# A change to a kernel

A Trainium2 kernel in Tile. Each change is traced through the code before it is run; then its result is given, and at the end why.

## The inputs

From the reference program:

~~~python
D_MODEL = 1024
BATCH = 1
SEQ = 256
DEPTH = 2
GRID_W = 64
CTX_LEN = 256
EPS = 1e-6
MIX_W = D_MODEL
S5_W = D_MODEL // 4
S5_GROUP = 16
S5_GROUPS = S5_W // S5_GROUP
S5_STATE = 64
MLA_V = 64
MLA_W = D_MODEL // 2
MLA_HEADS = MLA_W // MLA_V
MLA_NOPE = 64
MLA_ROPE = 32
MLA_Q_RANK = 384
MLA_KV_RANK = 256
MLA_SCALE = 1.0 / math.sqrt(MLA_NOPE + MLA_ROPE)
ROPE_BASE = 10000.0
Q_BLOCK = 128
HY_W = D_MODEL // 4
HY_ORDER = 2
HY_POS_EMB = 33
HY_FILTER_W = 64
HY_MIN_DECAY = math.log(1e-2) / 1.5
HY_MAX_DECAY = math.log(1e-2) / 0.3
P_IN = S5_W + MLA_Q_RANK + MLA_KV_RANK + MLA_ROPE + 3 * HY_W
MOE_GROUPS = 4
MOE_PER_GROUP = 8
MOE_EXPERTS = MOE_GROUPS * MOE_PER_GROUP
MOE_TOP_K = 2
MOE_HIDDEN = 512
MOE_BLOCK = 256
kernel_name = 'hybrid_s5_mla_hyena_hmoe_diffusion'
~~~

The reference program's inputs, by name, type and shape:

~~~text
x: float32 [1, 256, 1024]
c: float32 [1, 1024]
ctx: float32 [1, 256, 1024]
c_ctx: float32 [1024]
ada_w: float32 [2, 1024, 6144]
ada_b: float32 [2, 6144]
norm1_g: float32 [2, 1024]
norm2_g: float32 [2, 1024]
w_in: float32 [2, 1024, 1696]
s5_lambda_re: float32 [2, 2, 16, 64]
s5_lambda_im: float32 [2, 2, 16, 64]
s5_log_dt: float32 [2, 2, 16]
s5_b_re: float32 [2, 2, 16, 64, 16]
s5_b_im: float32 [2, 2, 16, 64, 16]
s5_c_re: float32 [2, 2, 16, 16, 64]
s5_c_im: float32 [2, 2, 16, 16, 64]
s5_d: float32 [2, 256]
s5_glu_w: float32 [2, 256, 256]
mla_q_norm_g: float32 [2, 384]
mla_kv_norm_g: float32 [2, 256]
mla_w_uq: float32 [2, 384, 768]
mla_w_ukv: float32 [2, 256, 1024]
hy_short_w: float32 [2, 3, 768]
hy_short_b: float32 [2, 768]
hy_f_w1: float32 [2, 33, 64]
hy_f_b1: float32 [2, 64]
hy_f_w2: float32 [2, 64, 64]
hy_f_b2: float32 [2, 64]
hy_f_w3: float32 [2, 64, 1024]
hy_f_b3: float32 [2, 1024]
hy_f_freq: float32 [2, 2, 64]
hy_bias: float32 [2, 2, 256]
mix_norm_g: float32 [2, 1024]
w_out: float32 [2, 1024, 1024]
moe_w_group: float32 [2, 1024, 4]
moe_w_expert: float32 [2, 1024, 32]
moe_w1: float32 [2, 32, 1024, 512]
moe_w3: float32 [2, 32, 1024, 512]
moe_w2: float32 [2, 32, 512, 1024]
final_g: float32 [1024]
~~~

## The kernel

This version passes the check below. Parts that the changes do not touch are left out, as marked.

~~~python
import math
from contextlib import ExitStack
import numpy as np
import concourse.bass as bass
import concourse.tile as tile
from concourse import mybir
F32 = mybir.dt.float32
F32R = mybir.dt.float32r
BF = mybir.dt.bfloat16
I32 = mybir.dt.int32
AF = mybir.ActivationFunctionType
OP = mybir.AluOpType
AX = mybir.AxisListType
D = 1024
NT = 512
NS = 256
KD = 8
EPS = 1e-6
HEADS = 8
SCALE = 1.0 / math.sqrt(96.0)
NE = 32
CAP = 64
MAGIC = 12582912.0
INV2PI = 1.0 / (2.0 * math.pi)
C1 = 6.28125
C2 = 2.0 * math.pi - 6.28125
PI_CLIP = 3.1415925
BIG = 1.0e30
CP_ADAB, CP_N1, CP_N2, CP_QG, CP_KVG, CP_MIX, CP_SW, CP_SB, CP_D = 0, 48, 56, 64, 67, 69, 77, 95, 101
CP_W = 105
def seg(s):
    return slice(s * NS, (s + 1) * NS)
def build(tc, A, dbg=None):
    nc = tc.nc
    dbg = dbg or {}
    ctx = ExitStack()
    cpool = ctx.enter_context(tc.tile_pool(name="cpool", bufs=1))
    wpool = ctx.enter_context(tc.tile_pool(name="wpool", bufs=5))
    ps = ctx.enter_context(tc.tile_pool(name="ps", bufs=8, space=bass.MemoryType.PSUM))
    cnt = [0]
    def uid(n):
        cnt[0] += 1
        return f"{n}_{cnt[0]}"
    def dump(name, ap):
        if name in dbg:
            nc.sync.dma_start(dbg[name], ap)
    def cons(shape, dt=F32, tag=None):
        t = uid(tag or "c")
        return cpool.tile(shape, dt, name=t, tag=t)
    def bank(p=128, n=512, dt=F32):
        return ps.tile([p, n], dt, name=uid("b"), tag="ps")
    def wpage():
        return wpool.tile([128, 1024], F32, name=uid("w"), tag="st")
    def load(src, p=128, pool=None):
        t = pool.tile([128, 1024], F32, name=uid("w"), tag="mw", bufs=15) if pool else wpage()
        n = 1
        for s in src.shape[1:]:
            n *= s
        flat = src
        if len(src.shape) == 3:
            flat = src.rearrange("p a b -> p (a b)")
        nc.sync.dma_start(t[:p, :n], flat)
        return t
    def act(out, in_, f, **kw):
        nc.scalar.activation(out, in_, f, **kw)
    ident = cons([128, 128], tag="ident")
    nc.sync.dma_start(ident, A["ident"])
    sel = cons([128, 2], tag="sel")
    nc.sync.dma_start(sel, A["sel"])
    xT = cons([128, KD, NT], tag="xT")
    nc.sync.dma_start(xT, A["xT"])
    cT = cons([128, KD, 2], tag="cT")
    nc.sync.dma_start(cT, A["cT"])
    ones = cons([128, 128], tag="ones")
    nc.vector.memset(ones, 1.0)
    epsT = cons([128, 1], tag="eps")
    nc.vector.memset(epsT, EPS)
    hpi = cons([128, 1], tag="hpi")
    nc.vector.memset(hpi, math.pi / 2)
    cact = cons([128, KD, 32], tag="cact")
    nc.vector.memset(cact, 0.0)
    act(cact[:, :, 0:2], cT, AF.Silu)
    iotaN = cons([128, NT], tag="iotaN")
    nc.gpsimd.iota(iotaN, pattern=[[1, NT]], base=0, channel_multiplier=0, allow_small_or_imprecise_dtypes=True)
    triu = cons([128, 128], BF, tag="triu")
    trf = cons([128, 128], tag="trf")
    nc.sync.dma_start(trf, A["triu"])
    nc.vector.tensor_copy(triu, trf)
    onesb = cons([128, 128], BF, tag="onesb")
    nc.vector.memset(onesb, 1.0)
    desc = cons([128, 8], tag="desc")
    nc.sync.dma_start(desc, A["desc"])
    tokid = cons([128, 4], tag="tokid")
    nc.sync.dma_start(tokid, A["tokid"])
    chps, mods, A1s, A2s = [], [], [], []
    for i in range(2):
        chp = cons([128, CP_W], tag="chp")
        nc.sync.dma_start(chp, A["chpack"][i])
        chps.append(chp)
        mods.append(cons([128, 48, 2], tag="mod"))
        A1s.append(cons([128, KD, 2], tag="A1"))
        A2s.append(cons([128, KD, 2], tag="A2"))
    def ada_part(i, part):
        b = [bank(), bank()]
        for k in range(KD):
            w = load(A["adaw"][i, part, k])
            q = k % 4
            for h in range(2):
                nc.tensor.matmul(b[h][32 * q:32 * q + 32, :], cact[:, k, :], w[:, h * 512:(h + 1) * 512],
                                 start=(k < 4), stop=(k >= 4), tile_position=(0, 32 * q))
        s = cpool.tile([128, 2, 512], F32, name=uid("adas"), tag="adas")
        act(s[:, 0], b[0], AF.Copy)
        nc.vector.tensor_copy(s[:, 1], b[1])
        o = bank()
        for c in range(KD):
            nc.tensor.matmul(o[:, 2 * c:2 * c + 2], s[:, c // 4, (c % 4) * 128:(c % 4 + 1) * 128], sel,
                             start=True, stop=True)
        m = mods[i][:, part * 8:part * 8 + 8, :]
        nc.vector.tensor_add(m, o[:, 0:16].rearrange("p (a b) -> p a b", b=2),
                             chps[i][:, CP_ADAB + part * 8:CP_ADAB + part * 8 + 8, None].to_broadcast([128, 8, 2]))
        if part in (1, 4):
            t = (A1s if part == 1 else A2s)[i]
            g = chps[i][:, (CP_N1 if part == 1 else CP_N2):][:, 0:8, None].to_broadcast([128, 8, 2])
            nc.vector.scalar_tensor_tensor(t, m, 1.0, g, op0=OP.add, op1=OP.mult)
    def rstd_of(pool, tiles, nch, n=NT):
        b = bank(n=n)
        for j, t in enumerate(tiles):
            sq = pool(512)[:, 0:n]
            act(sq, t, AF.Square)
            nc.tensor.matmul(b, ones, sq, start=(j == 0), stop=(j == len(tiles) - 1))
        r = pool(512)[:, 0:n]
        act(r, b, AF.Sqrt, scale=1.0 / nch, bias=epsT)
        nc.vector.reciprocal(r, r)
        return r
    def modulate(pool, dst, rstd, As, shift, s0):
        for k in range(KD):
            modulate_k(dst[k], k, rstd, As, shift, s0)
    def modulate_k(dst, k, rstd, As, shift, s0):
        o = s0 * NS
        for s in range(s0, 2):
            d = dst[:, s * NS - o:(s + 1) * NS - o]
            nc.vector.scalar_tensor_tensor(d, xT[:, k, seg(s)], As[:, k, s:s + 1],
                                           rstd[:, s * NS - o:(s + 1) * NS - o], op0=OP.mult, op1=OP.mult)
            act(d, d, AF.Identity, bias=shift[:, k, s:s + 1])
    def sin_reduced(pool, x, shape):
        k = pool.tile(shape, F32, name=uid("rk"), tag="rk", bufs=2)
        nc.vector.tensor_scalar(k, x, INV2PI, MAGIC, op0=OP.mult, op1=OP.add)
        nc.vector.tensor_scalar(k, k, MAGIC, None, op0=OP.subtract)
        nc.vector.scalar_tensor_tensor(x, k, -C1, x, op0=OP.mult, op1=OP.add)
        nc.vector.scalar_tensor_tensor(x, k, -C2, x, op0=OP.mult, op1=OP.add)
        nc.vector.tensor_scalar(x, x, PI_CLIP, -PI_CLIP, op0=OP.min, op1=OP.max)
    def mixer(i):
        chp, mod, A1, A2 = chps[i], mods[i], A1s[i], A2s[i]
        s0 = i
        mctx = ExitStack()
        mx = mctx.enter_context(tc.tile_pool(name=f"mx{i}", bufs=23))
        sm = mctx.enter_context(tc.tile_pool(name=f"sm{i}", bufs=1))
        def page(n=1024):
            if n <= 512:
                return mx.tile([128, n], F32, name=uid("hp"), tag="hp", bufs=23)
            return mx.tile([128, n], F32, name=uid("pg"), tag="pg")
        def small(shape, tag=None, dt=F32, bufs=1):
            t = tag or uid("s")
            return sm.tile(shape, dt, name=uid("s"), tag=t, bufs=bufs)
        sp = wpool.tile([128, 1024], F32, name=uid("s5b"), tag="st")
        nc.sync.dma_start(sp, A["s5bc"][i])
        br, bi, cr, ci = (sp[:, j * 256:(j + 1) * 256].rearrange("p (g h) -> p g h", h=16) for j in range(4))
        lam = small([128, 3, 16])
        nc.sync.dma_start(lam, A["s5lam"][i])
        lre, lim, ldt = lam[:, 0], lam[:, 1], lam[:, 2]
        dt = small([128, 16])
        act(dt, ldt, AF.Exp)
        ang = small([128, 16])
        mag = small([128, 16])
        nc.vector.tensor_mul(mag, lre, dt)
        nc.vector.tensor_mul(ang, lim, dt)
# ... lines 177 to 183 left out
        P = small([128, 2, 9, 16])
# ... lines 185 to 187 left out
        nc.vector.tensor_mul(P[:, 1, 1], mag, sn)
        q = small([128, 6, 16])
        nc.vector.tensor_mul(q[:, 0], lre, lre)
        nc.vector.tensor_mul(q[:, 1], lim, lim)
        nc.vector.tensor_add(q[:, 0], q[:, 0], q[:, 1])
        nc.vector.reciprocal(q[:, 0], q[:, 0])
        nc.vector.tensor_scalar(q[:, 1], P[:, 0, 1], -1.0, None, op0=OP.add)
        nc.vector.tensor_mul(q[:, 2], q[:, 1], lre)
        nc.vector.tensor_mul(q[:, 3], P[:, 1, 1], lim)
        nc.vector.tensor_add(q[:, 2], q[:, 2], q[:, 3])
        nc.vector.tensor_mul(q[:, 2], q[:, 2], q[:, 0])
        nc.vector.tensor_mul(q[:, 4], P[:, 1, 1], lre)
        nc.vector.tensor_mul(q[:, 5], q[:, 1], lim)
        nc.vector.tensor_sub(q[:, 4], q[:, 4], q[:, 5])
        nc.vector.tensor_mul(q[:, 4], q[:, 4], q[:, 0])
        qr = q[:, 2, :, None].to_broadcast([128, 16, 16])
        qi = q[:, 4, :, None].to_broadcast([128, 16, 16])
        B = small([128, 2, 16, 16])
        tb = page()
        t1 = tb[:, 0:256].rearrange("p (g h) -> p g h", h=16)
        nc.vector.tensor_mul(B[:, 0], br, qr)
        nc.vector.tensor_mul(t1, bi, qi)
        nc.vector.tensor_sub(B[:, 0], B[:, 0], t1)
        nc.vector.tensor_mul(B[:, 1], bi, qr)
        nc.vector.tensor_mul(t1, br, qi)
        nc.vector.tensor_add(B[:, 1], B[:, 1], t1)
        tp = small([128, 2, 4, 16])
        for n, m in ((1, 1), (2, 2), (4, 4)):
            a_r, a_i = P[:, 0, 1:1 + m], P[:, 1, 1:1 + m]
            b_r = P[:, 0, n:n + 1].to_broadcast([128, m, 16])
            b_i = P[:, 1, n:n + 1].to_broadcast([128, m, 16])
            o_r, o_i = P[:, 0, n + 1:n + 1 + m], P[:, 1, n + 1:n + 1 + m]
            nc.vector.tensor_mul(o_r, a_r, b_r)
# ... lines 221 to 225 left out
        PR = small([128, 2, 9, 16])
# ... lines 227 to 229 left out
        PV = small([128, 2, 8, 16])
        nc.vector.tensor_copy(PV[0:64], P[0:64, :, 7::-1])
        nc.vector.tensor_copy(PV[64:128], P[64:128, :, 0:8])
        L8 = small([128, 2, 2, 16])
        nc.vector.tensor_copy(L8[:, 0, 0], P[:, 0, 8])
        nc.vector.tensor_copy(L8[:, 0, 1], P[:, 0, 8])
        nc.vector.tensor_scalar(L8[:, 1, 0], P[:, 1, 8], -1.0, None, op0=OP.mult)
        nc.vector.tensor_copy(L8[:, 1, 1], P[:, 1, 8])
        R = [[page(), page()], [page(), page()]]
        R0 = small([128, 2, 16, 16])
        V = [[page(), page()], [page(), page()]]
        for hf in range(2):
            gs = slice(hf * 8, hf * 8 + 8)
            def bc(ap, n):
                return ap[:, gs, None, :].to_broadcast([128, 8, n, 16])
            def pw(t, j, n):
                return t[:, j].rearrange("p e g -> p g e")[:, gs, :, None].to_broadcast([128, 8, n, 16])
            def v4(t, n=8):
                return t.rearrange("p (g e h) -> p g e h", g=8, h=16)
            x = page()
            rr, ri = v4(R[0][hf]), v4(R[1][hf])
            prr = PR[:, 0, 1:9].rearrange("p e g -> p g e")[:, gs, :, None].to_broadcast([128, 8, 8, 16])
            pri = PR[:, 1, 1:9].rearrange("p e g -> p g e")[:, gs, :, None].to_broadcast([128, 8, 8, 16])
            nc.vector.tensor_mul(rr, prr, bc(cr, 8))
            nc.gpsimd.tensor_mul(v4(x), pri, bc(ci, 8))
            nc.vector.tensor_sub(rr, rr, v4(x))
            x2 = page()
            nc.vector.tensor_mul(ri, pri, bc(cr, 8))
            nc.gpsimd.tensor_mul(v4(x2), prr, bc(ci, 8))
            nc.vector.scalar_tensor_tensor(R[1][hf], R[1][hf], -1.0, x2, op0=OP.mult, op1=OP.subtract)
            vr, vi = v4(V[0][hf]), v4(V[1][hf])
            x3 = page()
            nc.vector.tensor_mul(vr, pw(PV, 0, 8), bc(B[:, 0], 8))
            nc.gpsimd.tensor_mul(v4(x3), pw(PV, 1, 8), bc(B[:, 1], 8))
            nc.vector.tensor_sub(vr, vr, v4(x3))
            x4 = page()
            nc.vector.tensor_mul(vi, pw(PV, 0, 8), bc(B[:, 1], 8))
            nc.gpsimd.tensor_mul(v4(x4), pw(PV, 1, 8), bc(B[:, 0], 8))
            nc.vector.tensor_add(vi, vi, v4(x4))
        nc.vector.tensor_copy(R0[:, 0], cr)
        nc.vector.tensor_scalar(R0[:, 1], ci, -1.0, None, op0=OP.mult)
        KT = page()
        KTv = KT[:, 0:960].rearrange("p (g d h) -> p g d h", g=4, h=16)
        kps = [bank(), bank(), bank(), bank()]
        BM = [[page(), page()], [page(), page()]]
        for d in range(2):
            for ri in range(2):
                m = BM[d][ri].rearrange("p (g h) -> p g h", g=16)[:, :, 0:32]
                nc.gpsimd.memset(BM[d][ri], 0.0)
                hp = slice(64 * d, 64 * d + 64)
                nc.vector.tensor_copy(BM[d][ri][hp, 0:512].rearrange("p (g h) -> p g h", g=16)[:, :, 0:16],
                                      B[hp, ri])
        for g in range(16):
            qd, g4 = g % 4, g // 4
            for d in range(2):
                b = kps[d * 2 + g4 // 2]
                o = (g4 % 2) * 144
                for ri in range(2):
                    lhs = BM[d][ri][:, g * 32:g * 32 + 32]
                    rows = slice(32 * qd, 32 * qd + 32)
                    nc.tensor.matmul(b[rows, o:o + 16], lhs, R0[:, ri, g], start=(ri == 0), stop=(ri == 1),
                                     tile_position=(0, 32 * qd))
                for ri in range(2):
                    lhs = BM[d][ri][:, g * 32:g * 32 + 32]
                    nc.tensor.matmul(b[rows, o + 16:o + 144], lhs, R[ri][g // 8][:, (g % 8) * 128:(g % 8) * 128 + 128],
                                     start=(ri == 0), stop=(ri == 1), tile_position=(0, 32 * qd))
        eye = small([128, 16])
        nc.sync.dma_start(eye, A["eye16"])
        dg = small([128, 4, 16])
        nc.vector.tensor_mul(dg, eye[:, None, :].to_broadcast([128, 4, 16]),
                             chp[:, CP_D:CP_D + 4, None].to_broadcast([128, 4, 16]))
        for x in range(2):
            f = kps[x][:, 0:288].rearrange("p (g e h) -> p g e h", g=2, h=16)
            bb = kps[2 + x][:, 0:288].rearrange("p (g e h) -> p g e h", g=2, h=16)
            kk = KTv[:, 2 * x:2 * x + 2]
            act(kk[:, :, 0:7], bb[:, :, 2:9], AF.Copy)
            act(kk[:, :, 8:15], f[:, :, 1:8], AF.Copy)
            nc.vector.tensor_add(kk[:, :, 7], f[:, :, 0], dg[:, 2 * x:2 * x + 2])
            nc.vector.tensor_add(kk[:, :, 7], kk[:, :, 7], bb[:, :, 0])
        nc.gpsimd.dma_start(A["kscr"][i], KT[:, 0:960])
        W = [page(), page()]
        for tau in range(8):
            for hf in range(2):
                src = A["kscr"][i].rearrange("(q h) (g d) -> h g q d", h=32, g=4)[
                    0:16, 2 * hf:2 * hf + 2, :, (7 - tau) * 16:(7 - tau) * 16 + 128]
                for g2 in range(2):
                    nc.gpsimd.dma_start(
                        W[hf][tau * 16:tau * 16 + 16, g2 * 512:g2 * 512 + 512].rearrange("p (q d) -> p q d", q=4),
                        src[:, g2])
        fz = page()
        nc.sync.dma_start(fz[0:33, 0:256], A["zT"])
        nc.sync.dma_start(fz[0:33, 256:320], A["fw1"][i])
        nc.sync.dma_start(fz[0:64, 320:388], A["fw2"][i])
        fw3 = load(A["fw3"][i], 65)
        dec = page(512)
        nc.sync.dma_start(dec, A["decay"].rearrange("p a b -> p (a b)"))
        Fm = page()
        nc.sync.dma_start(Fm, A["F"].rearrange("p a b -> p (a b)"))
        IF = page()
        nc.sync.dma_start(IF, A["IF"].rearrange("p a b -> p (a b)"))
        hyb = small([1, 512])
        nc.sync.dma_start(hyb, A["hyb"][i])
        w2b, b1, b2, f1, f2 = fz[0:64, 320:384], fz[0:64, 384:385], fz[0:64, 385:386], fz[0:64, 386:387], fz[0:64, 387:388]
        hA = page()
        hp = bank(64, 256)
        nc.tensor.matmul(hp, fz[0:33, 256:320], fz[0:33, 0:256], start=True, stop=True)
        h1 = hA[0:64, 0:256]
        nc.vector.tensor_scalar(h1, hp, b1, f1, op0=OP.add, op1=OP.mult)
        sin_reduced(sm, h1, [64, 256])
        act(h1, h1, AF.Sin)
        hp = bank(64, 256)
        nc.tensor.matmul(hp, w2b, h1, start=True, stop=True)
        h2 = hA[0:64, 256:512]
        nc.vector.tensor_scalar(h2, hp, b2, f2, op0=OP.add, op1=OP.mult)
        sin_reduced(sm, h2, [64, 256])
        nc.vector.memset(hA[64:65, 256:512], 1.0)
# ... lines 346 to 363 left out
        for r in range(2):
# ... lines 365 to 372 left out
            for t in range(2):
                nc.tensor.matmul(b, Fm[:, t * 512 + 256 + r * 128:t * 512 + 256 + (r + 1) * 128],
                                 dk[:, t * 512:(t + 1) * 512], start=(t == 0), stop=(t == 1))
            act(Kim[:, r * 512:(r + 1) * 512], b, AF.Copy)
        b = bank()
        for t in range(2):
            nc.tensor.matmul(b[0:1, :], Fm[:, t * 512 + 256:t * 512 + 257], sk[:, t * 512:(t + 1) * 512],
                             start=(t == 0), stop=(t == 1))
        nc.vector.memset(Kim[0:1, 0:512], 0.0)
        nc.vector.tensor_copy(KreB[0:1, :], b[0:1, :])
        rstd = rstd_of(page, [xT[:, k, :] for k in range(KD)], D)
        ada_part(i, 0)
        ada_part(i, 1)
        hT = []
        for k in range(KD // 2):
            t = page()
            hT += [t[:, 0:512], t[:, 512:1024]]
        modulate(sm, hT, rstd, A1, mod[:, 0:8, :], 0)
        if f"h{i}" in dbg:
# ... lines 392 to 394 left out
        def project(m, c0=0):
            w = load(A["win"][i, m])
            b = bank(n=NT - c0)
            for k in range(KD):
                nc.tensor.matmul(b, w[:, k * 128:(k + 1) * 128], hT[k][:, c0:], start=(k == 0), stop=(k == KD - 1))
            return b
# ... lines 401 to 417 left out
        U = page()
        for g4 in range(2):
# ... lines 420 to 422 left out
            (nc.vector.tensor_copy if g4 else nc.scalar.copy)(U[:, g4 * 512:(g4 + 1) * 512], b)
        def Ug(g):
            return U[:, (g % 8) * 128 + (g // 8) * 64:(g % 8) * 128 + (g // 8) * 64 + 64]
        Dr = [page(), page()]
        def Dv(s):
            return Dr[s // 32][:, (s % 32) * 32:(s % 32) * 32 + 32].rearrange("p (r g) -> p r g", r=2)
        for ri in range(2):
# ... lines 430 to 447 left out
        S = [page(), page()]
        def Sv(s):
            return S[s // 32][:, (s % 32) * 32:(s % 32) * 32 + 32].rearrange("p (r g) -> p r g", r=2)
        nc.vector.memset(Sv(0), 0.0)
        for s in range(63):
            a1 = sm.tile([128, 2, 16], F32, name=uid("sa"), tag="sa", bufs=2)
            a2 = sm.tile([128, 2, 16], F32, name=uid("sb"), tag="sb", bufs=2)
# ... lines 455 to 459 left out
        for s in range(s0, 2):
            sv = S[s].rearrange("p (c r g) -> p r g c", r=2, g=16)
            for ri in range(2):
                dst = Sc[ri].rearrange("p (g s c) -> p g s c", g=16, s=2)[:, :, s]
                act(dst[0:64], sv[0:64, ri], AF.Copy)
                nc.vector.tensor_copy(dst[64:128], sv[64:128, ri, :, ::-1])
        nch = nq // 8
        o0 = s0 * 32
        Yt = page()
        Ytv = Yt.rearrange("p (t g h) -> p g t h", t=8, g=8)
        for g4 in range(2):
            b = bank()
            for g in range(4):
                for m in range(2):
                    gg = m * 8 + g4 * 4 + g
                    o = b[nch * m:nch * m + nch, g * 128:(g + 1) * 128]
                    for n, (lhs, rhs) in enumerate(((Ug(gg)[:, o0:], W[gg // 8][:, (gg % 8) * 128:(gg % 8 + 1) * 128]),
                                                    (Sc[0][:, gg * 64 + o0:gg * 64 + 64], R[0][gg // 8][:, (gg % 8) * 128:(gg % 8 + 1) * 128]),
                                                    (Sc[1][:, gg * 64 + o0:gg * 64 + 64], R[1][gg // 8][:, (gg % 8) * 128:(gg % 8 + 1) * 128]))):
                        nc.tensor.matmul(o, lhs, rhs, start=(n == 0), stop=(n == 2), tile_position=(0, nch * m))
            rw = slice(0, 2 * nch)
            (nc.vector.tensor_copy if g4 else nc.scalar.copy)(
                Ytv[rw, g4 * 4:g4 * 4 + 4], b[rw].rearrange("p (g t h) -> p g t h", g=4, t=8))
        ys = page()
        ysv = ys[:, 0:2 * nq].rearrange("p (m c t) -> p m t c", m=2, t=8)
        for t4 in range(2):
            b = bank()
            for t in range(4):
                nc.tensor.transpose(b[:, t * 2 * nch:(t + 1) * 2 * nch],
                                    Yt[0:2 * nch, (t4 * 4 + t) * 128:(t4 * 4 + t + 1) * 128],
                                    ident[0:2 * nch, 0:2 * nch])
            bv = b[:, 0:8 * nch].rearrange("p (t m c) -> p t m c", t=4, m=2)
            for m in range(2):
# ... lines 493 to 591 left out
        for hp in range(HEADS // 2):
            ob = bank(n=nq)
            for hh in range(2):
                h = hp * 2 + hh
                st = sm.tile([128, 4, 4], F32, name=uid("st"), tag="st", bufs=2)
# ... lines 597 to 620 left out
                PT = page()
# ... lines 622 to 628 left out
                if s0 == 0:
                    PC = page(512)
# ... lines 631 to 650 left out
        nsg = 2 - s0
        def tokmajor(src):
            out = []
            for t in range(2):
                b = bank(n=nq)
                for s in range(nsg):
                    for m in range(2):
                        nc.tensor.transpose(b[:, s * 256 + m * 128:s * 256 + (m + 1) * 128],
                                            src[m][:, s * NS + t * 128:s * NS + (t + 1) * 128], ident)
                o = page(512)[:, 0:nq]
                (nc.vector.tensor_copy if t else nc.scalar.copy)(o, b)
                out.append(o)
            return out
        cur = tokmajor(hz[0:2])
        x1 = tokmajor(hz[2:4])
        yhy = []
        for o_ in range(2):
            X = []
            for m in range(4):
                b = bank(n=nq)
                for t in range(2):
                    nc.tensor.matmul(b, Fm[:, t * 512 + m * 128:t * 512 + (m + 1) * 128], cur[t], start=(t == 0), stop=(t == 1))
                X.append(b)
            Yf = []
            for r in range(2):
                ko = slice(r * 512 + o_ * 256, r * 512 + o_ * 256 + 256)
                def kb(t, sl=ko):
                    return t[:, None, sl].to_broadcast([128, nsg, 256])
                krB = kb(KreB, slice(o_ * 256, o_ * 256 + 256)) if r == 0 else kb(Kre)
                def sv(t):
                    return t.rearrange("p (s c) -> p s c", c=256)
# ... lines 682 to 699 left out
            else:
                for m in range(2):
                    b = bank(n=nq)
                    for s in range(nsg):
                        for k in range(4):
                            nc.tensor.matmul(b[:, s * NS:(s + 1) * NS], Yf[k][:, s * 256 + m * 128:s * 256 + (m + 1) * 128],
                                             IF[:, k * 256:(k + 1) * 256], start=(k == 0), stop=(k == 3))
                    nc.vector.tensor_mul(hz[4 + m], hz[4 + m], b)
                    yhy.append(hz[4 + m])
# ... lines 709 to 711 left out
        Y = []
        for tl, n in ((ytl, 256), (ymla, 512), (yhy, 256)):
            r = rstd_of(page, tl, n, nq)
            for t in tl:
                j = len(Y)
                nc.vector.scalar_tensor_tensor(t, t, chp[:, CP_MIX + j:CP_MIX + j + 1], r, op0=OP.mult, op1=OP.mult)
                Y.append(t)
        ada_part(i, 2)
        for m in range(KD):
            w = load(A["wout"][i, m])
            b = bank(n=nq)
            for k in range(KD):
                nc.tensor.matmul(b, w[:, k * 128:(k + 1) * 128], Y[k], start=(k == 0), stop=(k == KD - 1))
            for s in range(s0, 2):
                nc.vector.scalar_tensor_tensor(xT[:, m, seg(s)], b[:, s * NS - cq0:(s + 1) * NS - cq0],
                                               mod[:, 16 + m, s:s + 1], xT[:, m, seg(s)], op0=OP.mult, op1=OP.add)
        if f"xm{i}" in dbg:
            nc.sync.dma_start(dbg[f"xm{i}"], xT)
        return mctx
    def moe(i):
        chp, mod, A2 = chps[i], mods[i], A2s[i]
        s0 = i
        c0 = s0 * NS
        n = NT - c0
        nt = n // 128
        mctx = ExitStack()
        mo = mctx.enter_context(tc.tile_pool(name=f"mo{i}", bufs=1))
        pctx = ExitStack()
        pr = pctx.enter_context(tc.tile_pool(name=f"mr{i}", bufs=1))
        def half(k=512):
            return pr.tile([128, k], F32, name=uid("hf"), tag="hf", bufs=6)
        def keep(shape, dt=F32):
            t = uid("k")
            return mo.tile(shape, dt, name=t, tag=t)
        ada_part(i, 3)
        ada_part(i, 4)
        rstd = rstd_of(half, [xT[:, k, c0:] for k in range(KD)], D, n)
        rw = pr.tile([128, KD, 36], F32, name=uid("rw"), tag="rw")
        nc.sync.dma_start(rw, A["router"][i])
        hH = keep([128, nt, D], F32R)
        hL = keep([128, nt, D], F32R)
        lg = bank(36, n)
        for k in range(KD):
            t = half()[:, 0:n]
            modulate_k(t, k, rstd, A2, mod[:, 24:32, :], s0)
            nc.tensor.matmul(lg, rw[:, k, :], t, start=(k == 0), stop=(k == KD - 1))
            b = bank()
            for j in range(nt):
                nc.tensor.transpose(b[:, j * 128:(j + 1) * 128], t[:, j * 128:(j + 1) * 128], ident)
            bv = b[:, 0:n].rearrange("p (t c) -> p t c", c=128)
            hv = hH[:, :, k * 128:(k + 1) * 128]
            act(hv, bv, AF.Copy)
            nc.vector.tensor_sub(hL[:, :, k * 128:(k + 1) * 128], bv, hv.bitcast(F32))
        lgs = pr.tile([36, n], F32, name=uid("lgs"), tag="lgs")
# ... lines 766 to 769 left out
        L = pr.tile([128, nt, 36], F32, name=uid("L"), tag="L")
# ... lines 771 to 773 left out
        def sc(*shape):
            t = uid("r")
            return pr.tile([128, nt] + list(shape), F32, name=t, tag=t)
        def first_max(v, w, onehot, m):
            nc.vector.tensor_reduce(m, v, axis=AX.X, op=OP.max)
            nc.vector.tensor_tensor(onehot, v, m.to_broadcast([128, nt, w]), op=OP.is_equal)
            nc.vector.tensor_mul(onehot, onehot, desc[:, None, 0:w].to_broadcast([128, nt, w]))
            d = sc(1)
            nc.vector.tensor_reduce(d, onehot, axis=AX.X, op=OP.max)
            nc.vector.tensor_tensor(onehot, onehot, d.to_broadcast([128, nt, w]), op=OP.is_equal)
# ... lines 784 to 788 left out
        nc.vector.tensor_reduce(gs, ge, axis=AX.X, op=OP.add)
# ... lines 790 to 799 left out
        g1, g2 = sc(1), sc(1)
        nc.vector.tensor_sub(g2, v2, v1)
        act(g2, g2, AF.Exp)
        nc.vector.tensor_scalar(g1, g2, 1.0, None, op0=OP.add)
# ... lines 804 to 818 left out
        maskb = pr.tile([128, nt, NE], BF, name=uid("mb"), tag="mb")
# ... lines 820 to 826 left out
        nc.vector.scalar_tensor_tensor(pos, b[:, 0:nt * NE].rearrange("p (t e) -> p t e", e=NE), 1.0, maskf,
                                       op0=OP.add, op1=OP.mult)
        nc.vector.tensor_scalar(pos, pos, -1.0, None, op0=OP.add)
        b = bank()
        for t in range(nt):
            nc.tensor.matmul(b[0:1, 0:NE], onesb[:, 0:1], maskb[:, t, :], start=(t == 0), stop=(t == nt - 1))
        counts = keep([1, NE], I32)
        nc.vector.tensor_copy(counts, b[0:1, 0:NE])
        aux = keep([128, nt, NE, 4], F32R)
        nc.vector.memset(aux[:, :, :, 3].bitcast(F32), 0.0)
        nc.vector.tensor_copy(aux[:, :, :, 0], tokid[:, 0:nt, None].to_broadcast([128, nt, NE]))
        nc.vector.tensor_copy(aux[:, :, :, 1], gatef)
        nc.vector.tensor_sub(aux[:, :, :, 2], gatef, aux[:, :, :, 1].bitcast(F32))
        ada_part(i, 5)
        pctx.close()
        if f"pos{i}" in dbg:
            nc.sync.dma_start(dbg[f"pos{i}"], pos)
        def wk(shape, tag, bufs, dt=F32):
            return mo.tile(shape, dt, name=uid(tag), tag=tag, bufs=bufs)
        def expert(X, w13, w2):
            b = bank()
            for k in range(KD):
                for h in range(2):
                    nc.tensor.matmul(b[64 * h:64 * h + 64, :], X[:, k, :], w13[k][:, h * 512:(h + 1) * 512],
                                     start=(k == 0), stop=(k == KD - 1), tile_position=(0, 64 * h))
            h_ = wk([128, 256], "h", 2)
# ... lines 853 to 855 left out
            for j in range(2):
                nc.tensor.transpose(b[:, j * 128:(j + 1) * 128], h_[:, j * 128:(j + 1) * 128], ident)
            hT = wk([128, 2, 128], "hT", 2)
            nc.vector.tensor_copy(hT, b[:, 0:256].rearrange("p (a b) -> p a b", a=2))
# ... lines 860 to 866 left out
        def slot_info(G, ax):
            b = bank()
            for t in range(nt):
                nc.tensor.matmul(b[:, 0:ax.shape[2] * 4], G[t], ax[:, t].rearrange("p e c -> p (e c)"),
                                 start=(t == 0), stop=(t == nt - 1))
            return b
        def residual(b, k):
            for s in range(s0, 2):
                nc.vector.scalar_tensor_tensor(xT[:, k, seg(s)], b[:, s * NS - c0:(s + 1) * NS - c0],
                                               mod[:, 40 + k, s:s + 1], xT[:, k, seg(s)], op0=OP.mult, op1=OP.add)
        for e0 in range(0, NE, 4):
            G = wk([128, nt, 4, CAP], "G", 1, F32R)
# ... lines 879 to 881 left out
            for k2 in range(KD // 2):
                b = bank()
                for kk in range(2):
                    k = k2 * 2 + kk
                    for t in range(nt):
                        for j, hs in enumerate((hH, hL)):
                            nc.tensor.matmul(b[:, kk * 256:(kk + 1) * 256], hs[:, t, k * 128:(k + 1) * 128],
                                             G[:, t].rearrange("p e c -> p (e c)"),
                                             start=(t == 0 and j == 0), stop=(t == nt - 1 and j == 1))
                bv = b.rearrange("p (k e c) -> p k e c", k=2, e=4)
                for e in range(4):
                    (nc.vector.tensor_copy if e % 2 else nc.scalar.copy)(X4[e][:, k2 * 2:k2 * 2 + 2, :], bv[:, :, e])
            Ys, GTs = [], []
            for e in range(e0, e0 + 4):
                r = (e - e0) % 2
                w13 = [load(A["w13"][i, e, k], pool=mo) for k in range(KD)]
                w2 = [load(A["w2"][i, e, k], pool=mo) for k in range(4)]
                if r == 0:
                    bi = slot_info([G[:, t, e - e0:e - e0 + 2, :].rearrange("p e c -> p (e c)") for t in range(nt)],
                                   aux[:, :, e:e + 2, :])
                    idx = wk([128, 1], "idx", 2)
                    nc.vector.tensor_copy(idx, bi[:, 0:1])
                    wt = wk([128, 4], "wt", 2)
# ... lines 905 to 909 left out
                    Y = [wk([128, D], "Y", 4, F32R) for _ in range(2)]
                b = expert(X4[e - e0], w13, w2)
                for h in range(2):
                    rows = slice(64 * h, 64 * h + 64)
# ... lines 914 to 917 left out
                if r == 1:
                    GT = wk([128, n], "GT", 2, F32R)
# ... lines 920 to 923 left out
                with tc.If(v > CAP):
                    off = wk([128, 1], "off", 1)
                    nc.vector.memset(off, 0.0)
                    with tc.For_i(CAP, v, CAP):
# ... lines 928 to 939 left out
                        X = wk([128, KD, CAP], "X", 6)
# ... lines 941 to 969 left out
    with tc.tile_pool(name="fin", bufs=1) as fin:
        r = rstd_of(lambda k: fin.tile([128, k], F32, name=uid("fh"), tag="fh", bufs=4),
                    [xT[:, k, NS:] for k in range(KD)], D, NS)
        fg = fin.tile([128, KD], F32, name="fg", tag="fg")
        nc.sync.dma_start(fg, A["fg"])
        o = fin.tile([128, KD, NS], F32, name="fo", tag="fo")
# ... lines 976 to 979 left out
def prep(inputs):
# ... lines 981 to 983 left out
    def pk(a):
        return a.reshape(a.shape[:-1] + (a.shape[-1] // 128, 128))
# ... lines 986 to 1008 left out
    def ch(a):
        return a.reshape(2, -1, 128).transpose(0, 2, 1)
# ... lines 1011 to 1015 left out
    def dp(a):
        return a.reshape(2, 2, 16, 64, -1).transpose(0, 1, 3, 2, 4).reshape(2, 128, -1)
# ... lines 1018 to 1041 left out
    Fm = np.concatenate([np.cos(ang), -np.sin(ang)], 1)
# ... lines 1043 to 1046 left out
    IF = np.concatenate([wgt * np.cos(ang.T), -wgt * np.sin(ang.T)], 0)
    IF[256] = (-1.0) ** z(256) / 512
    o["IF"] = c(IF.reshape(4, 128, 256).transpose(1, 0, 2).astype(np.float32))
    rows = np.repeat(z(4), 64).astype(np.float32)
    colv = np.tile(z(64), 4).astype(np.float32)
# ... lines 1052 to 1054 left out
    for j in range(32):
        an[j] = (rows if j < 16 else colv) * inv[j % 8]
        sg[j] = -1.0 if j % 16 < 8 else 1.0
    o["rope"] = c(np.stack([np.tile(np.cos(an), (4, 1)), np.tile(sg * np.sin(an), (4, 1))], 1).astype(np.float32))
    t = np.linspace(0.0, 1.0, 256, dtype=np.float32)[:, None]
    fq = np.linspace(1e-4, 15, 16, dtype=np.float32)
    pa = ((2.0 * math.pi * z(256, dtype=np.float32) / 256)[:, None] * fq).astype(np.float32)
    o["zT"] = c(np.concatenate([t, np.cos(pa), -np.sin(pa)], -1).T.astype(np.float32))
    dl = np.abs(np.linspace(math.log(1e-2) / 1.5, math.log(1e-2) / 0.3, 256, dtype=np.float32))
    o["decay"] = c(np.exp(-t * dl).astype(np.float32).reshape(2, 128, 256).transpose(1, 0, 2))
    return o
_KSCR = (2, 128, 960)
def kernel(**inputs):
    import concourse.bacc as bacc
    from concourse.bass_utils import run_bass_kernel_spmd
    nc = bacc.Bacc("TRN2", target_bir_lowering=False, num_devices=1)
    arrays, A = {}, {}
    for name, a in prep(inputs).items():
        arrays["in_" + name] = a
        A[name] = nc.dram_tensor("in_" + name, a.shape, F32, kind="ExternalInput").ap()
    A["out"] = nc.dram_tensor("out_0", (128, KD, NS), F32, kind="ExternalOutput").ap()
    A["kscr"] = nc.dram_tensor("kscr", _KSCR, F32, kind="Internal").ap()
    with tile.TileContext(nc) as tc:
        build(tc, A)
    r = run_bass_kernel_spmd(nc, [arrays], core_ids=[0])
    o = r.results[0]["out_0"]
    return np.ascontiguousarray(o.transpose(2, 1, 0).reshape(1, NS, D))
~~~

## The check

Each version is built for the chip and then run in the instruction-level simulator with its race detector on. The run must end, and the outputs must be finite and agree with the reference within bounds. A version can fail by a data race, a semaphore race, a deadlock, NaN or inf, wrong values, a read of memory that it has not written, or a refusal by the build. The simulator fills memory that was never written with NaN and refuses most reads of bytes that still belong to an earlier tile. Tile gives a tile its slot at its first write; tiles of one tag take their slots in the order in which the code first writes them, while other ready work may be reordered; a deadlock over slots is found when the kernel is built. The race detector takes semaphore waits and drains, with what follows from them, as order. Queue order serves between TensorE's matmuls and transposes, except in the row-tile case below; on another engine it does not order a compute instruction's write after an earlier compute instruction's read, whatever the distance. It also counts as data races, when nothing orders them, two engines on one PSUM bank and 32-partition quadrant, reads included; two matmuls from different row tiles of one tiling mode into one bank and quadrant; and two Pool instructions in which different Q7 cores both read or both write the same 16 partitions, the cores being counted from each operand's start partition. A wait on an engine's compute instruction covers its earlier compute instructions. Most reads of SBUF or PSUM bytes last written under another tensor's name are refused, padding included.

## Change 1, to the kernel above

~~~diff
--- before.py
+++ after.py
@@ -26,6 +26,7 @@
 C2 = 2.0 * math.pi - 6.28125
 PI_CLIP = 3.1415925
 BIG = 1.0e30
+NPAGE, NHALF = 21, 20
 CP_ADAB, CP_N1, CP_N2, CP_QG, CP_KVG, CP_MIX, CP_SW, CP_SB, CP_D = 0, 48, 56, 64, 67, 69, 77, 95, 101
 CP_W = 105
 def seg(s):
@@ -35,7 +36,7 @@
     dbg = dbg or {}
     ctx = ExitStack()
     cpool = ctx.enter_context(tc.tile_pool(name="cpool", bufs=1))
-    wpool = ctx.enter_context(tc.tile_pool(name="wpool", bufs=5))
+    wpool = ctx.enter_context(tc.tile_pool(name="wpool", bufs=12))
     ps = ctx.enter_context(tc.tile_pool(name="ps", bufs=8, space=bass.MemoryType.PSUM))
     cnt = [0]
     def uid(n):
@@ -52,7 +53,7 @@
     def wpage():
         return wpool.tile([128, 1024], F32, name=uid("w"), tag="st")
     def load(src, p=128, pool=None):
-        t = pool.tile([128, 1024], F32, name=uid("w"), tag="mw", bufs=15) if pool else wpage()
+        t = pool.tile([128, 1024], F32, name=uid("w"), tag="mw") if pool else wpage()
         n = 1
         for s in src.shape[1:]:
             n *= s
@@ -83,9 +84,9 @@
     iotaN = cons([128, NT], tag="iotaN")
     nc.gpsimd.iota(iotaN, pattern=[[1, NT]], base=0, channel_multiplier=0, allow_small_or_imprecise_dtypes=True)
     triu = cons([128, 128], BF, tag="triu")
-    trf = cons([128, 128], tag="trf")
-    nc.sync.dma_start(trf, A["triu"])
-    nc.vector.tensor_copy(triu, trf)
+    trf = wpage()
+    nc.sync.dma_start(trf[:, 0:128], A["triu"])
+    nc.vector.tensor_copy(triu, trf[:, 0:128])
     onesb = cons([128, 128], BF, tag="onesb")
     nc.vector.memset(onesb, 1.0)
     desc = cons([128, 8], tag="desc")
@@ -100,7 +101,7 @@
         mods.append(cons([128, 48, 2], tag="mod"))
         A1s.append(cons([128, KD, 2], tag="A1"))
         A2s.append(cons([128, KD, 2], tag="A2"))
-    def ada_part(i, part):
+    def ada_part(i, part, tmp):
         b = [bank(), bank()]
         for k in range(KD):
             w = load(A["adaw"][i, part, k])
@@ -108,26 +109,30 @@
             for h in range(2):
                 nc.tensor.matmul(b[h][32 * q:32 * q + 32, :], cact[:, k, :], w[:, h * 512:(h + 1) * 512],
                                  start=(k < 4), stop=(k >= 4), tile_position=(0, 32 * q))
-        s = cpool.tile([128, 2, 512], F32, name=uid("adas"), tag="adas")
-        act(s[:, 0], b[0], AF.Copy)
-        nc.vector.tensor_copy(s[:, 1], b[1])
-        o = bank()
-        for c in range(KD):
-            nc.tensor.matmul(o[:, 2 * c:2 * c + 2], s[:, c // 4, (c % 4) * 128:(c % 4 + 1) * 128], sel,
-                             start=True, stop=True)
         m = mods[i][:, part * 8:part * 8 + 8, :]
-        nc.vector.tensor_add(m, o[:, 0:16].rearrange("p (a b) -> p a b", b=2),
-                             chps[i][:, CP_ADAB + part * 8:CP_ADAB + part * 8 + 8, None].to_broadcast([128, 8, 2]))
+        for h in range(2):
+            s = tmp(512)
+            (nc.vector.tensor_copy if h else nc.scalar.copy)(s, b[h])
+            o = bank()
+            for c in range(4):
+                nc.tensor.transpose(o[:, c * 128:(c + 1) * 128], s[:, c * 128:(c + 1) * 128], ident)
+            ov = o.rearrange("p (c q r) -> p c r q", c=4, q=4)[:, :, 0:2, :]
+            nc.vector.tensor_reduce(m[:, 4 * h:4 * h + 4, :, None], ov, axis=AX.X, op=OP.add)
+        nc.vector.tensor_add(m, m, chps[i][:, CP_ADAB + part * 8:CP_ADAB + part * 8 + 8, None].to_broadcast([128, 8, 2]))
         if part in (1, 4):
             t = (A1s if part == 1 else A2s)[i]
             g = chps[i][:, (CP_N1 if part == 1 else CP_N2):][:, 0:8, None].to_broadcast([128, 8, 2])
             nc.vector.scalar_tensor_tensor(t, m, 1.0, g, op0=OP.add, op1=OP.mult)
     def rstd_of(pool, tiles, nch, n=NT):
-        b = bank(n=n)
-        for j, t in enumerate(tiles):
+        acc = None
+        for t in tiles:
             sq = pool(512)[:, 0:n]
             act(sq, t, AF.Square)
-            nc.tensor.matmul(b, ones, sq, start=(j == 0), stop=(j == len(tiles) - 1))
+            if acc is not None:
+                nc.gpsimd.tensor_add(sq, sq, acc)
+            acc = sq
+        b = bank(n=n)
+        nc.tensor.matmul(b, ones, acc, start=True, stop=True)
         r = pool(512)[:, 0:n]
         act(r, b, AF.Sqrt, scale=1.0 / nch, bias=epsT)
         nc.vector.reciprocal(r, r)
@@ -153,11 +158,11 @@
         chp, mod, A1, A2 = chps[i], mods[i], A1s[i], A2s[i]
         s0 = i
         mctx = ExitStack()
-        mx = mctx.enter_context(tc.tile_pool(name=f"mx{i}", bufs=23))
+        mx = mctx.enter_context(tc.tile_pool(name=f"mx{i}", bufs=NPAGE))
         sm = mctx.enter_context(tc.tile_pool(name=f"sm{i}", bufs=1))
         def page(n=1024):
             if n <= 512:
-                return mx.tile([128, n], F32, name=uid("hp"), tag="hp", bufs=23)
+                return mx.tile([128, n], F32, name=uid("hp"), tag="hp", bufs=NHALF)
             return mx.tile([128, n], F32, name=uid("pg"), tag="pg")
         def small(shape, tag=None, dt=F32, bufs=1):
             t = tag or uid("s")
@@ -202,8 +207,8 @@
         nc.vector.tensor_mul(q[:, 4], q[:, 4], q[:, 0])
         qr = q[:, 2, :, None].to_broadcast([128, 16, 16])
         qi = q[:, 4, :, None].to_broadcast([128, 16, 16])
-        B = small([128, 2, 16, 16])
-        tb = page()
+        B = page(512).rearrange("p (r g h) -> p r g h", r=2, g=16)
+        tb = page(512)
         t1 = tb[:, 0:256].rearrange("p (g h) -> p g h", h=16)
         nc.vector.tensor_mul(B[:, 0], br, qr)
         nc.vector.tensor_mul(t1, bi, qi)
@@ -236,7 +241,7 @@
         nc.vector.tensor_scalar(L8[:, 1, 0], P[:, 1, 8], -1.0, None, op0=OP.mult)
         nc.vector.tensor_copy(L8[:, 1, 1], P[:, 1, 8])
         R = [[page(), page()], [page(), page()]]
-        R0 = small([128, 2, 16, 16])
+        R0 = page(512).rearrange("p (r g h) -> p r g h", r=2, g=16)
         V = [[page(), page()], [page(), page()]]
         for hf in range(2):
             gs = slice(hf * 8, hf * 8 + 8)
@@ -271,10 +276,9 @@
         KT = page()
         KTv = KT[:, 0:960].rearrange("p (g d h) -> p g d h", g=4, h=16)
         kps = [bank(), bank(), bank(), bank()]
-        BM = [[page(), page()], [page(), page()]]
+        BM = [[page(512), page(512)], [page(512), page(512)]]
         for d in range(2):
             for ri in range(2):
-                m = BM[d][ri].rearrange("p (g h) -> p g h", g=16)[:, :, 0:32]
                 nc.gpsimd.memset(BM[d][ri], 0.0)
                 hp = slice(64 * d, 64 * d + 64)
                 nc.vector.tensor_copy(BM[d][ri][hp, 0:512].rearrange("p (g h) -> p g h", g=16)[:, :, 0:16],
@@ -306,16 +310,16 @@
             act(kk[:, :, 8:15], f[:, :, 1:8], AF.Copy)
             nc.vector.tensor_add(kk[:, :, 7], f[:, :, 0], dg[:, 2 * x:2 * x + 2])
             nc.vector.tensor_add(kk[:, :, 7], kk[:, :, 7], bb[:, :, 0])
-        nc.gpsimd.dma_start(A["kscr"][i], KT[:, 0:960])
-        W = [page(), page()]
+        for qd in range(4):
+            nc.gpsimd.dma_start(A["kscr"][i][:, qd], KT[32 * qd:32 * qd + 16, 0:960])
+        W = mx.tile([128, 2048], F32, name=uid("W"), tag="W", bufs=1)
         for tau in range(8):
-            for hf in range(2):
-                src = A["kscr"][i].rearrange("(q h) (g d) -> h g q d", h=32, g=4)[
-                    0:16, 2 * hf:2 * hf + 2, :, (7 - tau) * 16:(7 - tau) * 16 + 128]
-                for g2 in range(2):
-                    nc.gpsimd.dma_start(
-                        W[hf][tau * 16:tau * 16 + 16, g2 * 512:g2 * 512 + 512].rearrange("p (q d) -> p q d", q=4),
-                        src[:, g2])
+            nc.gpsimd.dma_start(W[tau * 16:tau * 16 + 16, :].rearrange("p (g d) -> p g d", g=16),
+                                A["kscr"][i].rearrange("h q (g d) -> h (q g) d", g=4)[
+                                    :, :, (7 - tau) * 16:(7 - tau) * 16 + 128])
+        def Wg(g):
+            j = (g % 4) * 4 + g // 4
+            return W[:, j * 128:(j + 1) * 128]
         fz = page()
         nc.sync.dma_start(fz[0:33, 0:256], A["zT"])
         nc.sync.dma_start(fz[0:33, 256:320], A["fw1"][i])
@@ -325,9 +329,7 @@
         nc.sync.dma_start(dec, A["decay"].rearrange("p a b -> p (a b)"))
         Fm = page()
         nc.sync.dma_start(Fm, A["F"].rearrange("p a b -> p (a b)"))
-        IF = page()
-        nc.sync.dma_start(IF, A["IF"].rearrange("p a b -> p (a b)"))
-        hyb = small([1, 512])
+        hyb = page(512)[0:1, :]
         nc.sync.dma_start(hyb, A["hyb"][i])
         w2b, b1, b2, f1, f2 = fz[0:64, 320:384], fz[0:64, 384:385], fz[0:64, 385:386], fz[0:64, 386:387], fz[0:64, 387:388]
         hA = page()
@@ -381,8 +383,9 @@
         nc.vector.memset(Kim[0:1, 0:512], 0.0)
         nc.vector.tensor_copy(KreB[0:1, :], b[0:1, :])
         rstd = rstd_of(page, [xT[:, k, :] for k in range(KD)], D)
-        ada_part(i, 0)
-        ada_part(i, 1)
+        if i == 0:
+            ada_part(0, 0, page)
+            ada_part(0, 1, page)
         hT = []
         for k in range(KD // 2):
             t = page()
@@ -473,7 +476,7 @@
                 for m in range(2):
                     gg = m * 8 + g4 * 4 + g
                     o = b[nch * m:nch * m + nch, g * 128:(g + 1) * 128]
-                    for n, (lhs, rhs) in enumerate(((Ug(gg)[:, o0:], W[gg // 8][:, (gg % 8) * 128:(gg % 8 + 1) * 128]),
+                    for n, (lhs, rhs) in enumerate(((Ug(gg)[:, o0:], Wg(gg)),
                                                     (Sc[0][:, gg * 64 + o0:gg * 64 + 64], R[0][gg // 8][:, (gg % 8) * 128:(gg % 8 + 1) * 128]),
                                                     (Sc[1][:, gg * 64 + o0:gg * 64 + 64], R[1][gg // 8][:, (gg % 8) * 128:(gg % 8 + 1) * 128]))):
                         nc.tensor.matmul(o, lhs, rhs, start=(n == 0), stop=(n == 2), tile_position=(0, nch * m))
@@ -661,6 +664,10 @@
                 (nc.vector.tensor_copy if t else nc.scalar.copy)(o, b)
                 out.append(o)
             return out
+        Fm = page()
+        nc.sync.dma_start(Fm, A["F"].rearrange("p a b -> p (a b)"))
+        IF = page()
+        nc.sync.dma_start(IF, A["IF"].rearrange("p a b -> p (a b)"))
         cur = tokmajor(hz[0:2])
         x1 = tokmajor(hz[2:4])
         yhy = []
@@ -716,7 +723,7 @@
                 j = len(Y)
                 nc.vector.scalar_tensor_tensor(t, t, chp[:, CP_MIX + j:CP_MIX + j + 1], r, op0=OP.mult, op1=OP.mult)
                 Y.append(t)
-        ada_part(i, 2)
+        ada_part(i, 2, page)
         for m in range(KD):
             w = load(A["wout"][i, m])
             b = bank(n=nq)
@@ -743,8 +750,8 @@
         def keep(shape, dt=F32):
             t = uid("k")
             return mo.tile(shape, dt, name=t, tag=t)
-        ada_part(i, 3)
-        ada_part(i, 4)
+        ada_part(i, 3, half)
+        ada_part(i, 4, half)
         rstd = rstd_of(half, [xT[:, k, c0:] for k in range(KD)], D, n)
         rw = pr.tile([128, KD, 36], F32, name=uid("rw"), tag="rw")
         nc.sync.dma_start(rw, A["router"][i])
@@ -837,8 +844,12 @@
         nc.vector.tensor_copy(aux[:, :, :, 0], tokid[:, 0:nt, None].to_broadcast([128, nt, NE]))
         nc.vector.tensor_copy(aux[:, :, :, 1], gatef)
         nc.vector.tensor_sub(aux[:, :, :, 2], gatef, aux[:, :, :, 1].bitcast(F32))
-        ada_part(i, 5)
+        ada_part(i, 5, half)
+        if i == 0:
+            ada_part(1, 0, half)
+            ada_part(1, 1, half)
         pctx.close()
+        mb = mctx.enter_context(tc.tile_pool(name=f"mb{i}", bufs=12))
         if f"pos{i}" in dbg:
             nc.sync.dma_start(dbg[f"pos{i}"], pos)
         def wk(shape, tag, bufs, dt=F32):
@@ -894,8 +905,8 @@
             Ys, GTs = [], []
             for e in range(e0, e0 + 4):
                 r = (e - e0) % 2
-                w13 = [load(A["w13"][i, e, k], pool=mo) for k in range(KD)]
-                w2 = [load(A["w2"][i, e, k], pool=mo) for k in range(4)]
+                w13 = [load(A["w13"][i, e, k], pool=(mb if e % 2 else None)) for k in range(KD)]
+                w2 = [load(A["w2"][i, e, k], pool=(mb if e % 2 else None)) for k in range(4)]
                 if r == 0:
                     bi = slot_info([G[:, t, e - e0:e - e0 + 2, :].rearrange("p e c -> p (e c)") for t in range(nt)],
                                    aux[:, :, e:e + 2, :])
@@ -1063,7 +1074,7 @@
     dl = np.abs(np.linspace(math.log(1e-2) / 1.5, math.log(1e-2) / 0.3, 256, dtype=np.float32))
     o["decay"] = c(np.exp(-t * dl).astype(np.float32).reshape(2, 128, 256).transpose(1, 0, 2))
     return o
-_KSCR = (2, 128, 960)
+_KSCR = (2, 16, 4, 960)
 def kernel(**inputs):
     import concourse.bacc as bacc
     from concourse.bass_utils import run_bass_kernel_spmd
~~~

### Trace

1. Hunks in order.
- `NPAGE, NHALF = 21, 20` set the bufs of tags `pg` and `hp` (were 23 and 23).
- `wpool` goes from 5 to 12 slots of 4096 B.
- `load` loses `bufs=15`.
- `trf` moves from `cpool` to a `wpage()`.
- `ada_part` takes `tmp`; the `sel` matmul becomes four transposes and a `tensor_reduce`; `adas` goes.
- `rstd_of` sums squares on Pool, then runs one matmul.
- `B`, `tb`, `R0`, `BM`, `hyb` move to `page(512)`.
- `kscr` becomes (2,16,4,960) with four writes; `W` is one [128, 2048] tile of tag `W`, read by `Wg`.
- `Fm` is loaded twice and `IF` later.
- The `ada_part` calls for i=1, parts 0 and 1, move into `moe(0)`.
- Pool `mb` (12 bufs) opens after `pctx.close()`; even experts load from `wpool`.

2. Does the new `ada_part` give the same sums? Accumulator rows 32q+r hold data for r = 0, 1. The transpose of chunk c puts them at `o[:, c*128 + 32q + r]`. The view `p (c q r) -> p c r q`, cut to `0:2`, is [128,4,2,4], and reducing X sums q. The output `m[:, 4h:4h+4, :, None]` is [128,4,2,1]. For h=0 it covers chunks 0..3 and for h=1 chunks 4..7, as before. All 128 rows of `b[h]` are written, because `cact` has 32 columns, zeroed by memset. The four transposes in a bank accumulate nothing, so cleared written-bits do no harm. VectorE has one PSUM input. The values agree.

3. `rstd_of`: trip 0 sets `acc = sq0`; trip 1 adds `sq0` into `sq1`; with eight tiles the last trip leaves the full sum in `sq7`. Two slots live at once, against 20, 6 or 4 available. Pool touches only SBUF `sq` and `acc`, from partition 0 in both, so each core stays on its own rows. `ones.T @ acc` then gives the same total.

4. `kscr`: `[:, qd]` is [16,960] and receives `KT[32qd:32qd+16, 0:960]`. All 15 d blocks of `KT` are written: 0:7 and 8:15 by `act`, 7 by `tensor_add`. The read view merges q (stride 960) and g (stride 240) into 16 steps of 240. For tau=0 d runs 112..240, for tau=3 64..192, for tau=7 0..128, all inside 240. Column block j is q*4+g4. `Wg(gg)` uses `(g % 4) * 4 + g // 4`; the kernel matmuls put group g in quadrant g%4 with g4 = g//4. For gg=5, j = 1*4+1 = 5; for gg=6, j = 9, which is q=2, g4=1. The mapping holds. Writes and reads overlap in DRAM through the same tensor that carried one write and its reads before; Tile tracks those accesses.

5. Are the new page users written before they are read? `B[:, 0]` and `B[:, 1]` are both filled before `BM`; `R0` halves are filled by copy and scale; `BM` has a 512-wide memset, and the lhs slice for g=15 ends at 512. `hyb` is DMA-written on its one row. `trf` is loaded over 0:128 and only that is read. `Fm` is rebound and loaded before the `X` matmuls; `IF` is loaded before its visible uses. Hidden lines could use them, so that part stays undecided.

6. Slots: `pg` falls by two, while the middle of the mixer drops `IF` and both old `W` pages, and the early part drops four `BM` pages. `hp` falls by three, and of its new users `B`, `R0` and `BM` end early. Peaks in the omitted lines cannot be counted. No slot cycle shows in print.

7. Does `mod` for i=1 exist in time? `moe(0)` runs `ada_part(1, 0, half)` and part 1, which also fills `A1s[1]`. `mixer(1)` reads them afterwards, and `chps[1]` is loaded at the top. Closed. Expert weights: an expert takes 8+4 = 12 loads, equal to the 12 slots of either pool.

8. Space in the mixer, since seven more `wpool` slots add 28672 B. The bytes per partition of `cpool` are:
- `xT` 16384, `iotaN` 2048, `cact` 1024, `ident` 512, `ones` 512;
- `triu` 256, `onesb` 256, `cT` 64, `desc` 32, `tokid` 16, `sel` 8, `epsT` and `hpi` 8;
- `chp` 2×420 = 840, `mod` 2×384 = 768, `A1` and `A2` 4×64 = 256.
The sum is 22984. `wpool` is 12×4096 = 49152. `mx` is 21×4096 = 86016, plus 20×2048 = 40960, plus `W` 8192, giving 135168. These three make 207304.

9. The `sm` pool gives every untagged `small` its own slot. Printed tiles: `lam` 192; `dt`, `ang`, `mag` 192; `P` 1152; `q` 384; `tp` 512; `PR` 1152; `PV` 1024; `L8` 256; `eye` 64; `dg` 256; `rk` 2×1024 = 2048; `sa` and `sb` 2×2×128 = 512; `st` 2×64 = 128. The sum is 7872, and omitted lines can only add to it. Total: 207304 + 7872 = 215176 B.

10. What is the limit? The Trainium skill's SBUF page gives 224 KiB active per partition on trn2, less 16 KiB of DMA-descriptor scratch, which leaves about 208 KiB = 212992 B. The total exceeds this by 2184 B. Could the pools not be live together? `cpool` and `wpool` are entered on `ctx` for the whole build, and `mx` and `sm` on the same `mctx`, so all four coexist. The kernel before had 22984+4608 in `cpool`, 20480 in `wpool`, 23×6144 = 141312 in `mx` and 7872+6144 in `sm`: 203400 B, which fits. The savings made (6144 in `mx`, 6144 in `sm`, 4608 in `cpool`) are 16896 against 28672 added, a growth of 11776, and only 9592 was free.

11. The MoE side, briefly: `cpool` and `wpool` 72136, `mb` 49152, and in `mo` `hH` and `hL` 32768, `Y` 16384, `X` 12288, `G` 4096, `GT` 4096, `h` and `hT` 4096, `aux` 2048. That is about 197000 B plus small and hidden tiles, a lesser concern. Parts of `expert` and `prep` are left out, and nothing is drawn from them.

12. Weighing: arithmetic, layout and ordering of the changed code trace as right. The mixer's pools need at least 215176 B per partition where about 212992 are usable, and that is met at build, before any simulation. The forecast is a refusal for lack of SBUF space. The remaining doubt is the exact usable size, and behind it slot peaks in the omitted lines.

Verdict before the run: the build refuses it (chance of passing: 19 in 100).

### Result

The version was refused by the build.

~~~text
ValueError: Not enough space for pool "sm0" with 7.8125 kb per partition, max_allocated=0 in MemoryType.SB. There was 5.25 kb per partition left
  Pool allocated at kernel.py:162
  line 1089, in kernel: build(tc, A)
  line 990, in build: ctx.close()
~~~

## Trying a fix

Steps 8 to 10 found this: `sm0` asks 7.8125 kb, 8000 B, and finds 5.25 kb, 5376 B. The missing 2624 B come from the 8192 B tag `W`. Two `wpage()` tiles free it without lowering `NPAGE`, `NHALF` or the 12 slots an expert fills.

~~~diff
--- before.py
+++ after.py
@@ -313,12 +313,13 @@
         for qd in range(4):
             nc.gpsimd.dma_start(A["kscr"][i][:, qd], KT[32 * qd:32 * qd + 16, 0:960])
-        W = mx.tile([128, 2048], F32, name=uid("W"), tag="W", bufs=1)
+        W = [wpage(), wpage()]
         for tau in range(8):
-            nc.gpsimd.dma_start(W[tau * 16:tau * 16 + 16, :].rearrange("p (g d) -> p g d", g=16),
-                                A["kscr"][i].rearrange("h q (g d) -> h (q g) d", g=4)[
-                                    :, :, (7 - tau) * 16:(7 - tau) * 16 + 128])
+            for x in range(2):
+                nc.gpsimd.dma_start(W[x][tau * 16:tau * 16 + 16, :].rearrange("p (g d) -> p g d", g=8),
+                                    A["kscr"][i].rearrange("h q (g d) -> h (q g) d", g=4)[
+                                        :, 8 * x:8 * x + 8, (7 - tau) * 16:(7 - tau) * 16 + 128])
         def Wg(g):
             j = (g % 4) * 4 + g // 4
-            return W[:, j * 128:(j + 1) * 128]
+            return W[j // 8][:, (j % 8) * 128:(j % 8 + 1) * 128]
         fz = page()
         nc.sync.dma_start(fz[0:33, 0:256], A["zT"])
~~~

Dropping tag `W` leaves 5376 + 8192 = 13568 B for the 8000 B of `sm0`. Column block j keeps its content, in tile j // 8. `wpool` passed with 5 slots before; two held pages still leave 10 for the mixer's other loads. The new risks are faults the refusal hid: slot peaks under 21 and 20 in left-out lines, or `mo0` beside `mb0`, near 198000 B plus hidden tiles. They weigh more than the patch itself. Chance of passing: 72 in 100.

The patched version passed the check.

The passing run confirms that `sm0` now fits, that 21 and 20 page slots suffice, and that the MoE pools fit too; the patched version was not run on a chip. The patch cures the fault. It gives up the single `W` tile: 16 reads of `kscr` where the change had 8, against 32 before it. Two `wpool` slots stay held until the `Yt` matmuls.

## Why change 1 failed

The deciding rule is that pools live together must fit the partition side by side. The build enforces it, the code supplies the sizes, and the Trainium skill's SBUF page supplies the approximate limit. Before the change `wpool` held only 5 slots, and the printed tiles came to 203400 B, which left about 9592 B free. Change 1 added 28672 B to `wpool` and saved only 16896 B elsewhere.

On a chip. The build refuses this version, so no program exists and nothing reaches a chip.

The trace in hindsight. The forecast was right. Steps 8 to 10 decided it, and they hold.

The true need of `sm0` is 128 B above the printed tiles, as step 9 allowed with "omitted lines can only add to it". The message leaves 5376 B where the trace's sums leave 5688 B; print does not explain the 312 B difference. The real shortfall is 2624 B against the computed minimum of 2184 B.

The message prints only the space left, so the exact limit stays unprinted. The slot peaks of step 6, which rested on left-out lines, are settled by the patched version: it passes with `NPAGE, NHALF = 21, 20` and with two more pages held in `wpool`. The MoE pools of step 11, which the patch leaves unchanged, fit too.

To carry over. When a change adds or deepens a pool, add up in bytes every pool live beside it, with each untagged `small` tile as its own slot, and set the savings against the growth before tracing anything else.
